# Final residual and RMS-norm phase merged into the expert block, with its buffers laid over the expert weights

A Trainium2 kernel in raw Bass, reviewed for correctness before it was run.

## The reference

~~~python
import jax, jax.numpy as jnp
from jax import lax
import numpy as np
D_MODEL = 2048
BATCH = 1
SEQ = 1024
DEPTH = 1
D_MIX = D_MODEL
D_CONV = D_MIX // 2
CONV_GROUPS = 8
CONV_WIDTH = 31
D_SSD = D_MIX - D_CONV
SSD_HEAD_DIM = 64
SSD_HEADS = D_SSD // SSD_HEAD_DIM
SSD_GROUPS = 2
SSD_STATE = 128
SSD_CONV_WIDTH = 4
SSD_CHUNK = 128
SSD_XBC = D_SSD + 2 * SSD_GROUPS * SSD_STATE
D_IN_TOTAL = 2 * D_CONV + D_SSD + SSD_XBC + SSD_HEADS
N_EXPERTS = 32
N_EXPERT_GROUPS = 8
EXPERTS_PER_GROUP = N_EXPERTS // N_EXPERT_GROUPS
TOP_K = 2
D_EXPERT = 512
MOE_BLOCK = 128
EPS = 1e-6
kernel_name = "hymba_conformer_ssd_grouped_moe_adaln"
def rms_norm(x, w):
    xf = x.astype(jnp.float32)
    y = xf * lax.rsqrt(jnp.mean(xf * xf, axis=-1, keepdims=True) + EPS)
    return (y * w.astype(jnp.float32)).astype(x.dtype)
def modulate(h, shift, scale):
    return h * (1 + scale[:, None, :]) + shift[:, None, :]
def causal_depthwise_conv(x, w, b):
    k, ch = w.shape
    y = lax.conv_general_dilated(
        x, w[:, None, :].astype(x.dtype), window_strides=(1,),
        padding=((k - 1, 0),), dimension_numbers=("NWC", "WIO", "NWC"),
        feature_group_count=ch)
    return y + b.astype(x.dtype)
def conformer_conv_group(a, g, dw_w, dw_b, ln_w, ln_b):
    u = a * jax.nn.sigmoid(g)
    u = causal_depthwise_conv(u, dw_w, dw_b)
    bsz, seq, ch = u.shape
    uf = u.astype(jnp.float32).reshape(bsz, seq, CONV_GROUPS, ch // CONV_GROUPS)
    mu = jnp.mean(uf, axis=-1, keepdims=True)
    var = jnp.mean(jnp.square(uf - mu), axis=-1, keepdims=True)
    uf = ((uf - mu) * lax.rsqrt(var + EPS)).reshape(bsz, seq, ch)
    uf = uf * ln_w.astype(jnp.float32) + ln_b.astype(jnp.float32)
    return jax.nn.silu(uf).astype(a.dtype)
def segsum(a):
    cs = jnp.cumsum(a, axis=-1)
    diff = cs[..., :, None] - cs[..., None, :]
    t = a.shape[-1]
    mask = jnp.tril(jnp.ones((t, t), dtype=bool))
    return jnp.where(mask, diff, -jnp.inf)
def ssd_chunked_scan(x, dt, a, bm, cm):
    bsz, seq, nh, hp = x.shape
    ng, ns = bm.shape[-2:]
    r = nh // ng
    q = SSD_CHUNK
    nc = seq // q
    xd = (x.astype(jnp.float32) * dt[..., None]).reshape(bsz, nc, q, ng, r, hp)
    da = (dt * a).reshape(bsz, nc, q, ng, r).transpose(0, 3, 4, 1, 2)
    bm = bm.astype(jnp.float32).reshape(bsz, nc, q, ng, ns)
    cm = cm.astype(jnp.float32).reshape(bsz, nc, q, ng, ns)
    da_cs = jnp.cumsum(da, axis=-1)
    decay_in = jnp.exp(segsum(da))
    cb = jnp.einsum("bclgn,bcsgn->bcgls", cm, bm)
    y_diag = jnp.einsum("bcgls,bgrcls,bcsgrp->bclgrp", cb, decay_in, xd)
    decay_states = jnp.exp(da_cs[..., -1:] - da_cs)
    states = jnp.einsum("bclgn,bgrcl,bclgrp->bcgrpn", bm, decay_states, xd)
    chunk_decay = jnp.exp(da_cs[..., -1])
    def step(h, inp):
        s_c, d_c = inp
        return h * d_c[..., None, None] + s_c, h
    h0 = jnp.zeros((bsz, ng, r, hp, ns), jnp.float32)
    _, prev = lax.scan(step, h0, (states.transpose(1, 0, 2, 3, 4, 5),
                                  chunk_decay.transpose(3, 0, 1, 2)))
    prev = prev.transpose(1, 0, 2, 3, 4, 5)
    y_off = jnp.einsum("bclgn,bcgrpn,bgrcl->bclgrp", cm, prev, jnp.exp(da_cs))
    return (y_diag + y_off).reshape(bsz, seq, nh, hp)
def ssd_group(z, xbc, dt_raw, conv_w, conv_b, a_log, dt_bias, d_skip, norm_w):
    bsz, seq, _ = z.shape
    gn = SSD_GROUPS * SSD_STATE
    xbc = jax.nn.silu(causal_depthwise_conv(xbc, conv_w, conv_b))
    xs = xbc[..., :D_SSD].reshape(bsz, seq, SSD_HEADS, SSD_HEAD_DIM)
    bm = xbc[..., D_SSD:D_SSD + gn].reshape(bsz, seq, SSD_GROUPS, SSD_STATE)
    cm = xbc[..., D_SSD + gn:].reshape(bsz, seq, SSD_GROUPS, SSD_STATE)
    dt = jax.nn.softplus(dt_raw.astype(jnp.float32) + dt_bias.astype(jnp.float32))
    a = -jnp.exp(a_log.astype(jnp.float32))
    y = ssd_chunked_scan(xs, dt, a, bm, cm)
    y = y + d_skip.astype(jnp.float32)[:, None] * xs.astype(jnp.float32)
    y = y.reshape(bsz, seq, D_SSD) * jax.nn.silu(z.astype(jnp.float32))
    yg = y.reshape(bsz, seq, SSD_GROUPS, D_SSD // SSD_GROUPS)
    yg = yg * lax.rsqrt(jnp.mean(yg * yg, axis=-1, keepdims=True) + EPS)
    return (yg.reshape(bsz, seq, D_SSD) * norm_w.astype(jnp.float32)).astype(z.dtype)
def grouped_route(h2d, w_router, router_bias):
    t = h2d.shape[0]
    s = jax.nn.sigmoid((h2d @ w_router).astype(jnp.float32))
    s_sel = s + router_bias.astype(jnp.float32)
    grp = s_sel.reshape(t, N_EXPERT_GROUPS, EXPERTS_PER_GROUP)
    grp_score = jnp.sum(lax.top_k(grp, TOP_K)[0], axis=-1)
    best = jnp.argmax(grp_score, axis=-1)
    keep = jnp.arange(N_EXPERT_GROUPS)[None, :] == best[:, None]
    masked = jnp.where(keep[..., None], grp, -jnp.inf).reshape(t, N_EXPERTS)
    _, idx = lax.top_k(masked, TOP_K)
    gw = jnp.take_along_axis(s, idx, axis=-1)
    gw = gw / jnp.sum(gw, axis=-1, keepdims=True)
    return idx, gw
def routed_experts(h2d, idx, gw, w_gate, w_up, w_down):
    t, d = h2d.shape
    n_assign = t * TOP_K
    e_flat = idx.reshape(n_assign)
    tok_flat = jnp.arange(n_assign) // TOP_K
    g_flat = gw.reshape(n_assign)
    order = jnp.argsort(e_flat)
    e_sorted, tok_sorted, g_sorted = e_flat[order], tok_flat[order], g_flat[order]
    counts = jnp.bincount(e_flat, length=N_EXPERTS)
    starts = jnp.cumsum(counts) - counts
    padded = ((counts + MOE_BLOCK - 1) // MOE_BLOCK) * MOE_BLOCK
    pends = jnp.cumsum(padded)
    pstarts = pends - padded
    dest = pstarts[e_sorted] + (jnp.arange(n_assign) - starts[e_sorted])
    n_blocks = n_assign // MOE_BLOCK + N_EXPERTS
    buf = jnp.zeros((n_blocks * MOE_BLOCK, d), h2d.dtype).at[dest].set(h2d[tok_sorted])
    block_expert = jnp.minimum(
        jnp.searchsorted(pends, jnp.arange(n_blocks) * MOE_BLOCK, side="right"),
        N_EXPERTS - 1)
    def expert_block(args):
        xb, e = args
        hb = jax.nn.silu(xb @ w_gate[e]) * (xb @ w_up[e])
        return hb @ w_down[e]
    out = lax.map(expert_block, (buf.reshape(n_blocks, MOE_BLOCK, d), block_expert))
    out = out.reshape(n_blocks * MOE_BLOCK, d)
    contrib = out[dest] * g_sorted[:, None].astype(out.dtype)
    return jnp.zeros((t, d), h2d.dtype).at[tok_sorted].add(contrib)
def hybrid_layer(x, c_act, w_mod, b_mod, norm1_w, w_in, conv_dw_w, conv_dw_b,
                 conv_ln_w, conv_ln_b, ssd_conv_w, ssd_conv_b, a_log, dt_bias,
                 d_skip, ssd_norm_w, w_out, norm2_w, w_router, router_bias,
                 w_gate, w_up, w_down):
    bsz, seq, d = x.shape
    mod = c_act @ w_mod + b_mod
    sh1, sc1, g1, sh2, sc2, g2 = jnp.split(mod, 6, axis=-1)
    h = modulate(rms_norm(x, norm1_w), sh1, sc1)
    proj = h @ w_in
    cuts = [D_CONV, 2 * D_CONV, 2 * D_CONV + D_SSD, 2 * D_CONV + D_SSD + SSD_XBC]
    conv_a, conv_g, z, xbc, dt_raw = jnp.split(proj, cuts, axis=-1)
    y_conv = conformer_conv_group(conv_a, conv_g, conv_dw_w, conv_dw_b, conv_ln_w, conv_ln_b)
    y_ssd = ssd_group(z, xbc, dt_raw, ssd_conv_w, ssd_conv_b, a_log, dt_bias, d_skip, ssd_norm_w)
    mix = jnp.concatenate([y_conv, y_ssd], axis=-1) @ w_out
    x = x + g1[:, None, :] * mix
    h = modulate(rms_norm(x, norm2_w), sh2, sc2).reshape(bsz * seq, d)
    idx, gw = grouped_route(h, w_router, router_bias)
    y = routed_experts(h, idx, gw, w_gate, w_up, w_down).reshape(bsz, seq, d)
    return x + g2[:, None, :] * y
def setup_inputs(seed: int = 0) -> dict:
    key = jax.random.key(seed)
    ks = jax.random.split(key, 26)
    f32 = jnp.float32
    n = lambda k, s, sc: jax.random.normal(k, s, f32) * sc
    gn = SSD_GROUPS * SSD_STATE
    dt0 = jnp.exp(jax.random.uniform(ks[13], (DEPTH, SSD_HEADS), f32)
                  * (np.log(0.1) - np.log(1e-3)) + np.log(1e-3))
    return {
        "x": n(ks[0], (BATCH, SEQ, D_MODEL), 1.0),
        "c": n(ks[1], (BATCH, D_MODEL), 1.0),
        "w_mod": n(ks[2], (DEPTH, D_MODEL, 6 * D_MODEL), 0.5 * D_MODEL ** -0.5),
        "b_mod": n(ks[3], (DEPTH, 6 * D_MODEL), 0.02),
        "norm1_w": 1.0 + n(ks[4], (DEPTH, D_MODEL), 0.02),
        "w_in": n(ks[5], (DEPTH, D_MODEL, D_IN_TOTAL), D_MODEL ** -0.5),
        "conv_dw_w": n(ks[6], (DEPTH, CONV_WIDTH, D_CONV), CONV_WIDTH ** -0.5),
        "conv_dw_b": n(ks[7], (DEPTH, D_CONV), 0.02),
        "conv_ln_w": 1.0 + n(ks[8], (DEPTH, D_CONV), 0.02),
        "conv_ln_b": n(ks[9], (DEPTH, D_CONV), 0.02),
        "ssd_conv_w": n(ks[10], (DEPTH, SSD_CONV_WIDTH, SSD_XBC), SSD_CONV_WIDTH ** -0.5),
        "ssd_conv_b": n(ks[11], (DEPTH, SSD_XBC), 0.02),
        "a_log": jnp.log(jax.random.uniform(ks[12], (DEPTH, SSD_HEADS), f32, 1.0, 16.0)),
        "dt_bias": dt0 + jnp.log(-jnp.expm1(-dt0)),
        "d_skip": 1.0 + n(ks[14], (DEPTH, SSD_HEADS), 0.02),
        "ssd_norm_w": 1.0 + n(ks[15], (DEPTH, D_SSD), 0.02),
        "w_out": n(ks[16], (DEPTH, D_MIX, D_MODEL), D_MIX ** -0.5),
        "norm2_w": 1.0 + n(ks[17], (DEPTH, D_MODEL), 0.02),
        "w_router": n(ks[18], (D_MODEL, N_EXPERTS), D_MODEL ** -0.5),
        "router_bias": n(ks[19], (N_EXPERTS,), 0.01),
        "w_gate": n(ks[20], (DEPTH, N_EXPERTS, D_MODEL, D_EXPERT), D_MODEL ** -0.5),
        "w_up": n(ks[21], (DEPTH, N_EXPERTS, D_MODEL, D_EXPERT), D_MODEL ** -0.5),
        "w_down": n(ks[22], (DEPTH, N_EXPERTS, D_EXPERT, D_MODEL), D_EXPERT ** -0.5),
        "final_norm_w": 1.0 + n(ks[23], (D_MODEL,), 0.02),
    }
def reference(x, c, w_mod, b_mod, norm1_w, w_in, conv_dw_w, conv_dw_b, conv_ln_w,
              conv_ln_b, ssd_conv_w, ssd_conv_b, a_log, dt_bias, d_skip, ssd_norm_w,
              w_out, norm2_w, w_router, router_bias, w_gate, w_up, w_down,
              final_norm_w):
    c_act = jax.nn.silu(c)
    for i in range(DEPTH):
        x = hybrid_layer(x, c_act, w_mod[i], b_mod[i], norm1_w[i], w_in[i],
                         conv_dw_w[i], conv_dw_b[i], conv_ln_w[i], conv_ln_b[i],
                         ssd_conv_w[i], ssd_conv_b[i], a_log[i], dt_bias[i],
                         d_skip[i], ssd_norm_w[i], w_out[i], norm2_w[i],
                         w_router, router_bias, w_gate[i], w_up[i], w_down[i])
    return rms_norm(x, final_norm_w)
_drawn_inputs = setup_inputs
def setup_inputs(seed=0):
    import zlib
    import numpy as np
    out = dict(_drawn_inputs(seed))
    spreads = {}
    factors = {'norm1_w': 3.723,
     'conv_dw_b': 13.842,
     'conv_ln_w': 21.635,
     'conv_ln_b': 23.286,
     'ssd_conv_b': 10.229,
     'd_skip': 51.264,
     'ssd_norm_w': 18.681,
     'final_norm_w': 8.13,
     'norm2_w': 4.422}
    for name, (base, spread) in spreads.items():
        noise = np.random.default_rng([zlib.crc32(name.encode()), seed]).standard_normal(out[name].shape)
        drawn = base * np.exp(spread * noise) if base else spread * noise
        out[name] = __import__('jax').numpy.asarray(drawn.astype(out[name].dtype))
    for name, factor in factors.items():
        out[name] = (out[name] * factor).astype(out[name].dtype)
    return out
~~~

## The kernel before

This version passed the check below.

Parts that the change does not touch are left out, as marked.

~~~python
from contextlib import ExitStack
import numpy as np
import concourse.bass as bass
from concourse import mybir
F32 = mybir.dt.float32
U32 = mybir.dt.uint32
I32 = mybir.dt.int32
F32R = mybir.dt.float32r
ALU = mybir.AluOpType
ACT = mybir.ActivationFunctionType
X = mybir.AxisListType.X
ds = bass.ds
P = 128
D = 2048
KT = D // P
SEQ = 1024
TT = SEQ // P
DC = 1024
DS = 1024
CT = DC // P
TAPS = 31
STAPS = 4
XBC = DS + 4 * P
XT = XBC // P
H = 16
HD = 64
COL_G, COL_Z, COL_XBC, COL_DT = DC, 2 * DC, 2 * DC + DS, 2 * DC + DS + XBC
E = 32
G = 8
FE = 512
FT = FE // P
BLK = 128
MAX_ITEMS = 2 * SEQ // BLK + E - 1
NI = MAX_ITEMS + 3
NONE = 8192
EPS = 1e-6
BIG = 1e30
V_TAP, V_CB, V_LNW, V_LNB, V_STAP, V_SB, V_SNW, V_D, NV = 0, 31, 32, 33, 34, 38, 39, 40, 41
# ... lines 39 to 45 left out
def hybrid_layer(nc, x, c, w_mod, b_mod, norm1_w, w_in, conv_dw_w, conv_dw_b, conv_ln_w, conv_ln_b,
# ... lines 47 to 51 left out
    def scratch(name, shape, dt=F32):
        return nc.dram_tensor(name, shape, dt, kind="Internal").ap()
# ... lines 54 to 65 left out
    def sem(name):
        assert name not in sems
        sems[name] = nc.alloc_semaphore(name=name)
# ... lines 69 to 73 left out
    def sb(stack, name, shape, dt=F32):
        return stack.enter_context(nc.sbuf_tensor(name, shape, dt))
# ... lines 76 to 79 left out
    with top:
        ps = top.enter_context(nc.psum_tensor("ps", [P, 8 * 512], F32))
# ... lines 82 to 99 left out
        NA, NB = CT, XT // 3
        ROWS, AHEAD = 3, 4
        with ExitStack() as st:
# ... lines 103 to 170 left out
            NPC = 2 * KT
# ... lines 172 to 182 left out
            def split_wait(eng, t):
                if by_vector(t):
                    eng.wait_ge(s_hld, (t - KT // 2) // 2 + 1)
                else:
                    eng.wait_ge(s_hlp, t + 1 if t < KT // 2 else KT // 2 + (t - KT // 2) // 2 + 1)
            with nc.Block() as block:
                @block.sync
                def _(sp):
                    for j in range(TT):
                        sp.dma_start(xin[:, j, :], x[j * P:(j + 1) * P, :]).then_inc(s_x[j], 16)
                    def first(k):
                        q, r = k // 3, k % 3
                        if q > 0:
                            sp.wait_ge(s_wsp[r], 1)
                        sp.dma_start(wraw_i[:, r, :, :], wi_v[:, 8 * q:8 * q + 8, ds((COL_G, 0, COL_Z)[r], P)]
                                     ).then_inc(s_w[r], 16)
# ... lines 199 to 214 left out
                    def load(r, q, col, it):
                        k = 2 * r + q
                        if not isinstance(col, int):
                            sp.lower_val(col * 4)
                        sp.wait_ge(s_wsp[k % 3], 2 * it + k // 3)
                        sp.dma_start(wraw_i[:, k % 3, :, :], wi_v[:, 8 * q:8 * q + 8, ds(col, P)]).then_inc(s_w[k % 3], 16)
                    with sp.Fori(1, NA) as it:
# ... lines 222 to 232 left out
                def _(pool):
# ... lines 234 to 238 left out
                    pool.memset(tris[:], 1.0).then_inc(s_const, 1)
                    pool.memset(epsc[:], EPS).then_inc(s_const, 1)
                    pool.memset(vecs[:], 0.0).then_inc(s_const, 1)
                    pool.wait_ge(s_const, 7)
# ... lines 243 to 271 left out
                def split_w(dve, k, it):
                    s = k % 3
                    dve.wait_ge(s_wr, 6 * it + k + 1)
                    dve.tensor_tensor(wil[:, s, :, :], wraw_i[:, s, :, :], wih[:, s, :, :].bitcast(F32),
                                      ALU.subtract).then_inc(s_wsp[s], 1)
                def proj(pe, r, it, halves=(0, 1)):
                    for q in halves:
                        s = (2 * r + q) % 3
                        first = isinstance(it, int) and it == 0
                        if first:
                            s = r
                            pe.wait_ge(s_wsp[s], q + 1)
                        else:
                            pe.wait_ge(s_wsp[s], 2 * it + (2 * r + q) // 3 + 1)
                        for k in range(8):
                            t = 8 * q + k
# ... lines 288 to 373 left out
                def act_square(act, n):
                    act.wait_ge(s_d, n)
                    act.wait_ge(s_ys, 16 * (n - 1))
                    act.activation(sq[:], dd[:], ACT.Square).then_inc(s_sq, 1)
                def act_sd(act, n):
                    act.wait_ge(s_var, n)
                    act.activation(sq[:], ps[:, 3072:4096], ACT.Sqrt, bias=epsc[:]).then_inc(s_sd, 1)
                def act_finish(act, n, tile):
                    act.wait_ge(s_nrm, n)
                    act.activation(sq[:], dd[:], ACT.Silu, scale=vecs[:, tile, V_LNW:V_LNW + 1].rearrange("p a b -> p (a b)"),
                                   bias=vecs[:, tile, V_LNB:V_LNB + 1].rearrange("p a b -> p (a b)")).then_inc(s_y, 1)
                    act.wait_ge(s_y, n)
                    act.dma_start(ycv_d[tile, :, :].rearrange("a p n -> (a p) n"), sq[:]).then_inc(s_ys, 16)
# ... lines 387 to 409 left out
                def act_xbc(act, r, it):
                    n = 3 * it + r
                    act.wait_ge(s_cb, n + 1)
                    act.wait_ge(s_xs, 16 * n)
                    act.activation(sg[:], acc[:], ACT.Silu).then_inc(s_xo, 1)
                    act.wait_ge(s_xo, n + 1)
                    act.dma_start(xbc_d[n, :, :], sg[:]).then_inc(s_xs, 16)
                @block.scalar
                def _(act):
# ... lines 419 to 431 left out
                    for g in range(2):
                        for j in range(4 * g, 4 * g + 4):
                            act.wait_ge(s_x[j], 16)
                            if j > 0:
                                act.wait_ge(s_sqd, j)
                            act.activation(junk[:], xin[:, j, :], ACT.Square, accum_out=ssq[:, j:j + 1]).then_inc(s_sqd, 1)
                        act.wait_ge(s_sqd, 4 * g + 4)
                        act.activation(std[:, 4 * g:4 * g + 4], ssq[:, 4 * g:4 * g + 4], ACT.Sqrt, bias=epsc[:],
                                       scale=1.0 / D).then_inc(s_std, 1)
                    for j in range(TT):
                        for q in range(4):
# ... lines 443 to 747 left out
        with ExitStack() as st:
# ... lines 749 to 777 left out
            LOOPED = TT - 2
# ... lines 779 to 784 left out
            with nc.Block() as block:
# ... lines 786 to 897 left out
                def _(act):
# ... lines 899 to 909 left out
                    def step(j, b, more=True):
                        act.wait_ge(s_yz, j + 1)
                        act.wait_ge(s_sum, j)
                        act.activation(ysq[:], yv[:], ACT.Square).then_inc(s_ysq, 1)
                        if more:
                            operands(j + 1, 1 - b)
                        act.wait_ge(s_sum, j + 1)
                        act.wait_ge(s_yf, j)
                        act.activation(rs[:].rearrange("p a b -> p (a b)"), ps[:, 3840:4096], ACT.Sqrt, bias=epsc[:],
                                       scale=1.0 / (4 * P)).then_inc(s_rs, 1)
                        act.wait_ge(s_yf, j + 1)
                        act.activation(toks(ysh, j), yn[:], ACT.Copy).then_inc(s_yh, 1)
# ... lines 922 to 927 left out
                N_OPER, N_OUT = 5, 6
# ... lines 929 to 1002 left out
        with ExitStack() as st:
# ... lines 1004 to 1031 left out
            KORD = list(range(CT, 2 * CT)) + list(range(CT))
            with nc.Block() as block:
# ... lines 1034 to 1080 left out
                def _(act):
# ... lines 1082 to 1093 left out
                    with act.Fori(0, 4) as n:
# ... lines 1095 to 1115 left out
                        for j in range(TT):
                            act.lower_val(n * (512 * 4))
                            act.wait_ge(s_res, TT * n + j + 1)
                            act.dma_start(x1_d[j * P:(j + 1) * P, ds(n * 512, 512)], xr[:, j, :]).then_inc(s_x1[j], 16)
                            act.wait_ge(s_sqp, TT * n + j)
                            act.activation(sqj[:], xr[:, j, :], ACT.Square,
                                           accum_out=ssqp[:, j, ds(n, 1)]).then_inc(s_sqp, 1)
                    for s in range(TT):
                        act.wait_ge(s_x1[s], 16 * 4)
                    act.wait_ge(s_ms3, 3 * 4 * 16)
                @block.vector
                def _(dve):
                    dve.memset(bmz[:], 0.0).then_inc(s_bz, 1)
# ... lines 1129 to 1139 left out
                    with dve.Fori(0, 4) as n:
# ... lines 1141 to 1143 left out
                        for v in range(3):
                            for q in range(KT // 2):
# ... lines 1146 to 1148 left out
                                if q == 0:
                                    dve.scalar_tensor_tensor(out=macc3[:, v, :], in0=w0, scalar=cact[:, 0:1], in1=bmz[:, v, :],
                                                             op0=ALU.mult, op1=ALU.add).then_inc(s_bu, 1)
                                    dve.wait_ge(s_bu, 3 * n + v + 1)
                                else:
                                    order(dve.scalar_tensor_tensor(out=macc3[:, v, :], in0=w0, scalar=cact[:, 2 * q:2 * q + 1],
                                                                   in1=macc3[:, v, :], op0=ALU.mult, op1=ALU.add))
# ... lines 1156 to 1159 left out
                        for j in range(TT):
                            if j < TT - 1:
                                dve.wait_ge(s_oa, (TT - 1) * n + j + 1)
                            else:
                                dve.wait_ge(s_wou[1], 8 * n + 8)
                            dve.wait_ge(s_res, TT * n + j)
# ... lines 1166 to 1169 left out
                            dve.tensor_tensor(xr[:, j, :], xr[:, j, :], tmp[:], ALU.add).then_inc(s_res, 1)
        ph23.close()
        g2row = sb(top, "g2row", [P, D])
        xf = sb(top, "xf", [P, 2, D])
        frow = sb(top, "frow", [P, D])
        ph24 = ExitStack()
        rex = sb(ph24, "rex", [P, TT, E])
        with ExitStack() as st:
            x1s = sb(st, "x1s", [P, TT, D])
# ... lines 1179 to 1187 left out
            MORD = (1, 0, 2)
# ... lines 1189 to 1195 left out
            s_h2s, s_scr = [sem(f"h2_stored{b}") for b in range(2)], sem("scale_row_ready")
            with nc.Block() as block:
                @block.sync
                def _(sp):
                    def x_tile(j):
                        if j >= 2:
                            sp.wait_ge(s_xt[j % 2], 16 * (j // 2))
                        sp.dma_start(x1s[:, j, :], x1_d[j * P:(j + 1) * P, :]).then_inc(s_xt[j % 2], 16)
                    for v in MORD[:2]:
                        sp.dma_start(mq[:, v, :], modq_d[v, :, :]).then_inc(s_mq[v], 16)
# ... lines 1206 to 1214 left out
                def _(act):
                    act.wait_ge(s_sq2, 1)
                    act.activation(std2[:], ssq2[:], ACT.Sqrt, bias=epsc[:], scale=1.0 / D).then_inc(s_std2, 1)
                    for n, dst in ((1, rows[:, 0, :]), (2, g2row[:])):
                        act.wait_ge(s_mr, n + 1)
                        act.activation(dst, ps[:, 2048 * (n % 2):2048 * (n % 2) + 2048], ACT.Copy).then_inc(s_mrd, 1)
                    with act.Fori(0, TT // 2) as i:
                        for b in range(2):
# ... lines 1223 to 1229 left out
                            act.activation(rex[:, ds(j, 1), :].rearrange("p a e -> p (a e)"), ps[:, 2048:2048 + E],
                                           ACT.Exp, scale=-1.0).then_inc(s_rex, 1)
                @block.gpsimd
                def _(pool):
# ... lines 1234 to 1238 left out
                    for b in range(2):
                        pool.wait_ge(s_h2s[b], 16 * (TT // 2))
                @block.vector
                def _(dve):
                    order = Order(dve, o_p4)
# ... lines 1244 to 1264 left out
                def _(pe):
# ... lines 1266 to 1275 left out
                    with pe.Fori(0, TT // 2) as i:
                        for b in range(2):
# ... lines 1278 to 1291 left out
                            last.then_inc(s_lg, 1)
        ph56 = ExitStack()
        NP, NRAW, NSPL = 12, 6, 4
        wraw = sb(ph56, "wraw", [P, NRAW, D])
        gix = sb(ph56, "gix", [P, NI], U32)
        oix = sb(ph56, "oix", [P, NI], U32)
        gws = sb(ph56, "gws", [P, NI])
        s_we = [sem(f"expert_w_loaded{s}") for s in range(NRAW)]
        we_g = w_gate.rearrange("e (p t) f -> e p t f", t=KT)
        we_u = w_up.rearrange("e (p t) f -> e p t f", t=KT)
        we_d = w_down.rearrange("e (p t) n -> e p t n", t=FT)
        GATE, UP, DOWN = 0, 1, 2
        STREAM = [(GATE, 1), (GATE, 2), (GATE, 3), (UP, 0), (UP, 1), (UP, 2), (UP, 3), (GATE, 0),
                  (DOWN, 0), (DOWN, 1), (DOWN, 2), (DOWN, 3)]
        NEXT_GATE = 7
        def load_piece(sp, e, kind, q, slot):
            e = ds(e, 1)
            if kind == DOWN:
                src = we_d[e, :, q, :].rearrange("a p n -> (a p) n")
            else:
                src = (we_g, we_u)[kind][e, :, 4 * q:4 * q + 4, :].rearrange("a p t f -> (a p) (t f)")
            sp.dma_start(wraw[:, slot, :], src).then_inc(s_we[slot], 16)
        with ExitStack() as st:
            def t3(name, a, b=None):
                return sb(st, name, [P, a] if b is None else [P, a, b])
            sgm, sel, msk, wv, o1, o2, ab = (t3(n, TT, E) for n in ("sgm", "sel", "msk", "wv", "o1", "o2", "ab"))
            q1, q2, q3, q4, gs, keep = (t3(n, TT, G) for n in ("q1", "q2", "q3", "q4", "gs", "keep"))
# ... lines 1319 to 1342 left out
            with nc.Block() as block:
                @block.sync
                def _(sp):
                    sp.dma_start(biasr[:], row_of(router_bias).broadcast_to((P, E))).then_inc(s_bi, 16)
                    load_piece(sp, 0, GATE, 0, 0)
                    for m in range(NRAW - 1):
                        load_piece(sp, 0, *STREAM[m], m + 1)
                    sp.wait_ge(s_tab, 1)
# ... lines 1351 to 1359 left out
                def _(pe):
# ... lines 1361 to 1368 left out
                    last.then_inc(s_ids, 1)
                @block.vector
                def _(dve):
                    order = Order(dve, o_p5)
                    tt = lambda o, a, b, op: order(dve.tensor_tensor(o, a, b, op))
                    ts = lambda o, a, s1, s2, p0, p1=None: order(
                        dve.tensor_scalar(o, a, s1, s2, p0, p1) if p1 is not None else dve.tensor_scalar(o, a, s1, s2, p0))
                    red = lambda o, a, op: order(dve.tensor_reduce(o, a, X, op))
                    dve.wait_ge(s_io, 3)
# ... lines 1378 to 1430 left out
                    for j in range(TT):
                        dst = tp[:, j + 1, :] if j < TT - 1 else cnt[:]
                        tt(dst, ps[:, 512 + E * j:512 + E * (j + 1)], tp[:, j, :], ALU.add)
                    tt(cmp8[:], cnt[:, :, None].broadcast_to((P, E, G)), thr[:, None, :].broadcast_to((P, E, G)), ALU.is_gt)
# ... lines 1435 to 1456 left out
                    ROW, NBLK, EXP, FIELD = range(4)
# ... lines 1458 to 1467 left out
                    tt(item[:], item[:], part[:, EXP, :], ALU.add)
                    tt(hot2[:], f128[:, None, 0:NI].broadcast_to((P, 2 * TT, NI)),
                       item[:, :, None].broadcast_to((P, 2 * TT, NI)), ALU.is_equal)
                    flat = lambda a: a[:].rearrange("p j k -> p (j k)")[:, :, None].broadcast_to((P, 2 * TT, NI))
                    tt(val[:, :, 0, :], hot2[:], flat(fid), ALU.mult)
                    dve.tensor_tensor(val[:, :, 1, :], hot2[:], flat(gw), ALU.mult).then_inc(s_hot, 1)
                    dve.wait_ge(s_ids, 1)
                    vid = ps[:, 1024:1024 + NI]
                    ts(oz[:], vid, 0.0, float(NONE + 1), ALU.is_equal, ALU.mult)
                    order(dve.scalar_tensor_tensor(out=oid[:], in0=vid, scalar=-1.0, in1=oz[:], op0=ALU.add, op1=ALU.add))
                    order(dve.tensor_copy(oix[:], oid[:]))
                    ts(oz[:], oid[:], float(SEQ) - 0.5, -float(SEQ), ALU.is_gt, ALU.mult)
                    tt(oid[:], oid[:], oz[:], ALU.add)
                    order(dve.tensor_copy(gix[:], oid[:]))
                    order(dve.tensor_copy(gws[:], ps[:, 1024 + NI:1024 + 2 * NI]))
        s_fr, s_xf = sem("final_w_loaded"), [sem(f"x1_reloaded{b}") for b in range(2)]
        with ExitStack() as st:
            whi = sb(st, "whi", [P, NSPL, D], F32R)
            wlo = sb(st, "wlo", [P, NSPL, D], F32R)
            xrow = sb(st, "xrow", [P, D])
            xhi = sb(st, "xhi", [P, KT, P], F32R)
            xlo = sb(st, "xlo", [P, KT, P], F32R)
            gsl = sb(st, "gsl", [P, FE])
            hb = sb(st, "hb", [P, FE])
            hhi = sb(st, "hhi", [P, FT, P], F32R)
            hlo = sb(st, "hlo", [P, FT, P], F32R)
            orow = sb(st, "orow", [P, D])
            tix = sb(st, "tix", [P, 1], U32)
            oixc = sb(st, "oixc", [P, 1], U32)
            pace = sb(st, "pace", [P, 1])
            s_wsp = [sem(f"expert_w_split{s}") for s in range(NRAW)]
            s_wu = [sem(f"expert_w_used{s}") for s in range(NSPL)]
            s_whi = sem("expert_w_rounded")
            s_xz, s_tix, s_oixc, s_xr2, s_xt2, s_xhi, s_xlo = (
                sem("rows_zeroed"), sem("row_index_ready"), sem("out_index_ready"), sem("rows_loaded"),
                sem("rows_transposed"), sem("rows_rounded"), sem("rows_split"))
            s_gs, s_hb, s_hbt, s_hhi, s_hlo, s_or, s_os = (
                sem("gate_silu"), sem("hidden_ready"), sem("hidden_transposed"), sem("hidden_rounded"),
                sem("hidden_split"), sem("out_rows_ready"), sem("out_rows_stored"))
            BANK_G, BANK_U, BANK_D, BANK_H, BANK_X = 0, 512, 1024, 3072, 3584
            XBANK = (BANK_X, BANK_H, BANK_X, BANK_X)
            def last_item(eng):
                return eng.value_load(nitems_d[0:1, 0:1], min_val=E - 1, max_val=MAX_ITEMS - 1)
            def expert(eng, i):
                return eng.value_load(items_d[ds(i, 1), 0:1], min_val=0, max_val=E - 1)
            def raw(m):
                return (m + 1) % NRAW
            def raw_turn(i, m):
                return i * (NP // NRAW) + (m + 1) // NRAW
            def spl(m):
                return (m + 1) % NSPL
            def spl_turn(i, m, last=False):
                return i * (NP // NSPL) + (m + 1) // NSPL - int(last and m > NEXT_GATE and spl(m) == spl(NEXT_GATE))
            with nc.Block() as block:
                @block.sync
                def _(sp):
                    n = last_item(sp)
                    for m in range(NRAW - 1, NP):
                        sp.wait_ge(s_wsp[raw(m)], raw_turn(0, m))
                        load_piece(sp, 1 if m == NEXT_GATE else 0, *STREAM[m], raw(m))
                    def loads(i, last=False):
                        e = expert(sp, i)
                        f = e if last else expert(sp, i + 1)
                        for v in (e, f):
                            sp.lower_val(v * (D * FE * 4))
                            sp.lower_val((v * (D * FE)) * 4)
                        for m in range(NP):
                            if not (last and m == NEXT_GATE):
                                sp.wait_ge(s_wsp[raw(m)], raw_turn(i, m))
                                load_piece(sp, f if m == NEXT_GATE else e, *STREAM[m], raw(m))
                    with sp.Fori(1, n) as i:
                        loads(i)
                    loads(n, last=True)
                    sp.dma_start(frow[:], bcast(final_norm_w, D)).then_inc(s_fr, 16)
                    for b in range(2):
                        sp.dma_start(xf[:, b, :], x1_d[b * P:(b + 1) * P, :]).then_inc(s_xf[b], 16)
                @block.gpsimd
                def _(pool):
                    def gather(i, col):
                        pool.tensor_copy(tix[:], col).then_inc(s_tix, 1)
                        pool.wait_ge(s_tix, i + 1)
                        pool.tensor_tensor(pace[:], ones[:, 0:1], ones[:, 0:1], ALU.mult)
                        pool.indirect_dma_start(out=xrow[:], out_offset=None, in_=h2_d[:, :],
                                                in_offset=bass.IndirectOffsetOnAxis(ap=tix[:], axis=0),
                                                bounds_check=x_rows, oob_is_err=False).then_inc(s_xr2, 16)
                    def scatter(i):
                        pool.wait_ge(s_or, i + 2)
                        pool.tensor_copy(oixc[:], oix[:, ds(i, 1)]).then_inc(s_oixc, 1)
                        pool.wait_ge(s_oixc, i + 1)
                        pool.tensor_tensor(pace[:], ones[:, 0:1], ones[:, 0:1], ALU.mult)
                        pool.indirect_dma_start(out=ybuf_d[:, :],
                                                out_offset=bass.IndirectOffsetOnAxis(ap=oixc[:], axis=0),
                                                in_=orow[:], in_offset=None,
                                                bounds_check=y_rows, oob_is_err=False).then_inc(s_os, 16)
                    x_rows = pool.value_load(nitems_d[0:1, 1:2], min_val=0, max_val=SEQ - 1)
                    y_rows = pool.value_load(nitems_d[0:1, 2:3], min_val=0, max_val=2 * SEQ - 1)
                    pool.memset(xrow[:], 0.0).then_inc(s_xz, 1)
                    pool.wait_ge(s_xz, 1)
                    gather(0, gix[:, 0:1])
                    pool.wait_ge(s_xt2, 4)
                    gather(1, gix[:, 1:2])
                    n = last_item(pool)
                    with pool.Fori(0, n) as i:
                        pool.wait_ge(s_xt2, 4 * i + 8)
                        gather(i + 2, gix[:, ds(i + 2, 1)])
                        scatter(i)
                    scatter(n)
                    pool.wait_ge(s_xr2, 16 * n + 32)
                    pool.wait_ge(s_os, 16 * n + 16)
                def transpose_group(pe, q):
                    for a in range(4):
                        last = pe.transpose(ps[:, XBANK[q] + a * P:XBANK[q] + (a + 1) * P],
                                            xrow[:].rearrange("p (m t) -> p t m", t=KT)[:, 4 * q + a, :], ident[:])
                    last.then_inc(s_xt2, 1)
                def columns(pe, m, kind, q, ks=range(4)):
                    bank = (BANK_G, BANK_U)[kind]
                    s = spl(m)
                    for k in ks:
                        t, w = 4 * q + k, slice(FE * k, FE * (k + 1))
                        dst = ps[:, bank:bank + FE]
                        pe.matmul(dst, xhi[:, t, :], whi[:, s, w], start=(t == 0), stop=False)
                        pe.matmul(dst, xhi[:, t, :], wlo[:, s, w], start=False, stop=False)
                        last = pe.matmul(dst, xlo[:, t, :], whi[:, s, w], start=False, stop=(t == KT - 1))
                    if ks[-1] == 3:
                        last.then_inc(s_wu[s], 1)
                @block.tensor
                def _(pe):
                    pe.wait_ge(s_xr2, 16)
                    for q in range(4):
                        if q >= 2:
                            pe.wait_ge(s_xlo, (1, 3)[q - 2])
                        transpose_group(pe, q)
                    pe.wait_ge(s_wsp[0], 1)
                    columns(pe, -1, GATE, 0)
                    def work(i, last=False):
                        for m, (kind, q) in enumerate(STREAM[:NEXT_GATE]):
                            pe.wait_ge(s_wsp[raw(m)], raw_turn(i, m) + 1)
                            if kind == GATE:
                                pe.wait_ge(s_xlo, 4 * i + q + 1)
# ... lines 1607 to 1612 left out
                        if not last:
                            pe.wait_ge(s_wsp[raw(m)], raw_turn(i, m) + 1)
                            pe.wait_ge(s_gs, i + 1)
                            pe.wait_ge(s_xlo, 4 * i + 5)
# ... lines 1617 to 1627 left out
                        for t in range(FT):
                            m = NEXT_GATE + 1 + t
                            s = spl(m)
                            pe.wait_ge(s_wsp[raw(m)], raw_turn(i, m) + 1)
                            for q in range(4):
                                dst, w = ps[:, BANK_D + 512 * q:BANK_D + 512 * q + 512], slice(512 * q, 512 * q + 512)
# ... lines 1634 to 1647 left out
                def round_w(act, i, m, last=False):
                    act.wait_ge(s_we[raw(m)], 16 * raw_turn(i, m) + 16)
                    if not (isinstance(i, int) and spl_turn(i, m) == 0):
                        act.wait_ge(s_wu[spl(m)], spl_turn(i, m, last))
                    act.activation(whi[:, spl(m), :], wraw[:, raw(m), :], ACT.Copy).then_inc(s_whi, 1)
                def round_rows(act, i, q):
                    act.wait_ge(s_xt2, 4 * i + q + 1)
# ... lines 1655 to 1657 left out
                def _(act):
# ... lines 1659 to 1663 left out
                    def work(i, last=False):
# ... lines 1665 to 1679 left out
                        act.activation(hhi[:].rearrange("p a b -> p (a b)"), ps[:, BANK_H:BANK_H + 512], ACT.Copy).then_inc(s_hhi, 1)
                        round_w(act, i, 11, last)
                        if not last:
                            round_w(act, i + 1, 0)
                            round_rows(act, i + 1, 3)
                            for m in range(1, 4):
                                round_w(act, i + 1, m)
                        act.wait_ge(s_wu[spl(11)], spl_turn(i, 11, last) + 1)
                        act.wait_ge(s_or, i + 1)
                        act.wait_ge(s_os, 16 * i)
                        act.activation(orow[:], ps[:, BANK_D:BANK_D + D], ACT.Copy, scale=gws[:, ds(i, 1)]).then_inc(s_or, 1)
                    n = last_item(act)
                    with act.Fori(0, n) as i:
                        work(i)
                    work(n, last=True)
                def split_w(dve, i, m, last=False):
                    dve.wait_ge(s_whi, i * NP + m + 2 - int(last and m > NEXT_GATE))
                    dve.tensor_tensor(wlo[:, spl(m), :], wraw[:, raw(m), :], whi[:, spl(m), :].bitcast(F32),
                                      ALU.subtract).then_inc(s_wsp[raw(m)], 1)
                def split_rows(dve, i, q):
                    dve.wait_ge(s_xhi, 4 * i + q + 1)
                    dve.tensor_tensor(xlo[:, 4 * q:4 * q + 4, :].rearrange("p a b -> p (a b)"), ps[:, XBANK[q]:XBANK[q] + 512],
                                      xhi[:, 4 * q:4 * q + 4, :].bitcast(F32).rearrange("p a b -> p (a b)"),
                                      ALU.subtract).then_inc(s_xlo, 1)
                @block.vector
                def _(dve):
                    dve.memset(orow[:], 0.0).then_inc(s_or, 1)
                    split_w(dve, 0, -1)
                    for q in range(4):
                        split_rows(dve, 0, q)
                    for m in range(4):
# ... lines 1711 to 1725 left out
                            split_rows(dve, i + 1, 2)
                        dve.wait_ge(s_hhi, i + 1)
                        dve.tensor_tensor(hlo[:].rearrange("p a b -> p (a b)"), ps[:, BANK_H:BANK_H + 512],
                                          hhi[:].bitcast(F32).rearrange("p a b -> p (a b)"), ALU.subtract).then_inc(s_hlo, 1)
                        split_w(dve, i, 10, last)
                        split_w(dve, i, 11, last)
                        if not last:
                            split_w(dve, i + 1, 0)
                            split_rows(dve, i + 1, 3)
                            for m in range(1, 4):
                                split_w(dve, i + 1, m)
                    n = last_item(dve)
                    with dve.Fori(0, n) as i:
                        work(i)
                    work(n, last=True)
        ph56.close()
        ph24.close()
        with ExitStack() as st:
            y1 = sb(st, "y1", [P, 3, D])
            y2 = sb(st, "y2", [P, 3, D])
            of = sb(st, "of", [P, 2, D])
            xs = sb(st, "xs", [P, TT - 2, D])
            junk3 = sb(st, "junk3", [P, D])
            ssq3 = sb(st, "ssq3", [P, TT])
            rst3 = sb(st, "rst3", [P, TT])
            s_y1 = [sem(f"y_loaded{b}") for b in range(3)]
            s_xs = [sem(f"x1_rest_loaded{b}") for b in range(TT - 2)]
            s_yg, s_sum3, s_sq3, s_std3, s_of3, o_p7 = (
                sem("y_combined"), sem("residual_combined"), sem("combined_squared"), sem("combined_std"),
                sem("final_ready"), sem("p7_order"))
            s_out = [sem(f"out_stored{b}") for b in range(2)]
            def x1_tile(j):
                return xf[:, j, :] if j < 2 else xs[:, j - 2, :]
            with nc.Block() as block:
                @block.sync
                def _(sp):
                    for j in range(TT):
                        b = j % 3
                        if j >= 3:
                            sp.wait_ge(s_sum3, j - 2)
                        sp.dma_start(y1[:, b, :], ybuf_d[j * P:(j + 1) * P, :]).then_inc(s_y1[b], 16)
                        sp.dma_start(y2[:, b, :], ybuf_d[SEQ + j * P:SEQ + (j + 1) * P, :]).then_inc(s_y1[b], 16)
                        if j >= 2:
                            sp.dma_start(xs[:, j - 2, :], x1_d[j * P:(j + 1) * P, :]).then_inc(s_xs[j - 2], 16)
                @block.scalar
                def _(act):
                    def square(j):
                        act.wait_ge(s_sum3, j + 1)
                        act.activation(junk3[:], x1_tile(j), ACT.Square, accum_out=ssq3[:, j:j + 1]).then_inc(s_sq3, 1)
                        act.wait_ge(s_sq3, j + 1)
                        act.activation(rst3[:, j:j + 1], ssq3[:, j:j + 1], ACT.Sqrt, bias=epsc[:], scale=1.0 / D).then_inc(s_std3, 1)
                    for j in range(TT):
                        square(j)
                        if j >= 1:
                            act.wait_ge(s_of3, j)
                            act.dma_start(out[(j - 1) * P:j * P, :], of[:, (j - 1) % 2, :]).then_inc(s_out[(j - 1) % 2], 16)
                    act.wait_ge(s_of3, TT)
                    act.dma_start(out[(TT - 1) * P:TT * P, :], of[:, (TT - 1) % 2, :]).then_inc(s_out[(TT - 1) % 2], 16)
                    for b in range(2):
                        act.wait_ge(s_out[b], 16 * (TT // 2))
                @block.vector
                def _(dve):
                    order = Order(dve, o_p7)
                    def combine(j):
                        b = j % 3
                        dve.wait_ge(s_y1[b], 32 * (j // 3) + 32)
                        order(dve.tensor_tensor(y1[:, b, :], y1[:, b, :], y2[:, b, :], ALU.add))
                        order(dve.tensor_tensor(y1[:, b, :], y1[:, b, :], g2row[:], ALU.mult))
                        if j < 2:
                            dve.wait_ge(s_xf[j], 16)
                        else:
                            dve.wait_ge(s_xs[j - 2], 16)
                        dve.tensor_tensor(x1_tile(j), x1_tile(j), y1[:, b, :], ALU.add).then_inc(s_sum3, 1)
                    def finish(j):
                        b = j % 2
                        dve.wait_ge(s_std3, j + 1)
                        order(dve.reciprocal(rst3[:, j:j + 1], rst3[:, j:j + 1]))
                        if j >= 2:
                            dve.wait_ge(s_out[b], 16 * (j // 2))
                        dve.scalar_tensor_tensor(out=of[:, b, :], in0=x1_tile(j), scalar=rst3[:, j:j + 1],
                                                 in1=frow[:], op0=ALU.mult, op1=ALU.mult).then_inc(s_of3, 1)
                    dve.wait_ge(s_fr, 16)
                    combine(0)
                    for j in range(1, TT):
                        combine(j)
                        finish(j - 1)
                    finish(TT - 1)
_INS = ["x", "c", "w_mod", "b_mod", "norm1_w", "w_in", "conv_dw_w", "conv_dw_b", "conv_ln_w", "conv_ln_b",
        "ssd_conv_w", "ssd_conv_b", "a_log", "dt_bias", "d_skip", "ssd_norm_w", "w_out", "norm2_w",
        "w_router", "router_bias", "w_gate", "w_up", "w_down", "final_norm_w"]
_OUT = (1, SEQ, D)
def kernel(**inputs):
    import concourse.bacc as bacc
    from concourse.bass_utils import run_bass_kernel_spmd
    nc = bacc.Bacc("TRN2", target_bir_lowering=False, num_devices=1)
    arrays, args = {}, []
    for name in _INS:
        a = np.ascontiguousarray(inputs[name])
        arrays[f"in_{name}_dram"] = a
        args.append(nc.dram_tensor(f"in_{name}_dram", a.shape, mybir.dt.from_np(a.dtype), kind="ExternalInput").ap())
    args.append(nc.dram_tensor("out_0_dram", _OUT, F32, kind="ExternalOutput").ap())
    hybrid_layer(nc, *args)
    r = run_bass_kernel_spmd(nc, [arrays], core_ids=[0])
    return r.results[0]["out_0_dram"]
~~~

## The change

The last phase (add the two expert outputs, scale by the gate row, add the residual, normalise, store) moves from its own block to the tail of the expert block. This removes a block boundary and lets the x1 reloads start while the last expert is still computing. The x1 tiles go into `wraw` slots as their last weight piece is split, and `y1`, `y2`, `of` and `junk3` are placed over `whi`, `wlo` and `xhi`. The add of the two expert rows moves from the Vector engine to GpSimd to shorten the Vector chain.

~~~diff
--- before.py
+++ after.py
@@ -1479,13 +1479,15 @@
                     ts(oz[:], oid[:], float(SEQ) - 0.5, -float(SEQ), ALU.is_gt, ALU.mult)
                     tt(oid[:], oid[:], oz[:], ALU.add)
                     order(dve.tensor_copy(gix[:], oid[:]))
                     order(dve.tensor_copy(gws[:], ps[:, 1024 + NI:1024 + 2 * NI]))
-        s_fr, s_xf = sem("final_w_loaded"), [sem(f"x1_reloaded{b}") for b in range(2)]
+        s_fr, s_xf = sem("final_w_loaded"), [sem(f"x1_reloaded{j}") for j in range(TT)]
         with ExitStack() as st:
+            w_at = (nc.sbuf_base + 31) // 32 * 32
             whi = sb(st, "whi", [P, NSPL, D], F32R)
             wlo = sb(st, "wlo", [P, NSPL, D], F32R)
             xrow = sb(st, "xrow", [P, D])
+            junk_at = (nc.sbuf_base + 31) // 32 * 32
             xhi = sb(st, "xhi", [P, KT, P], F32R)
             xlo = sb(st, "xlo", [P, KT, P], F32R)
             gsl = sb(st, "gsl", [P, FE])
             hb = sb(st, "hb", [P, FE])
@@ -1503,8 +1505,22 @@
                 sem("rows_transposed"), sem("rows_rounded"), sem("rows_split"))
             s_gs, s_hb, s_hbt, s_hhi, s_hlo, s_or, s_os = (
                 sem("gate_silu"), sem("hidden_ready"), sem("hidden_transposed"), sem("hidden_rounded"),
                 sem("hidden_split"), sem("out_rows_ready"), sem("out_rows_stored"))
+            y1 = nc.alloc_sbuf_tensor_at("y1", [P, 3, D], F32, offset=w_at)
+            y2 = nc.alloc_sbuf_tensor_at("y2", [P, 3, D], F32, offset=w_at + 12 * D)
+            of = nc.alloc_sbuf_tensor_at("of", [P, 2, D], F32, offset=w_at + 24 * D)
+            junk3 = nc.alloc_sbuf_tensor_at("junk3", [P, D], F32, offset=junk_at)
+            ssq3 = sb(st, "ssq3", [P, TT])
+            rst3 = sb(st, "rst3", [P, TT])
+            s_y1 = [sem(f"y_loaded{b}") for b in range(3)]
+            s_ya, s_sum3, s_sq3, s_std3, s_of3, o_p7 = (
+                sem("y_added"), sem("residual_combined"), sem("combined_squared"), sem("combined_std"),
+                sem("final_ready"), sem("p7_order"))
+            s_out = [sem(f"out_stored{b}") for b in range(2)]
+            FREED = (1, 6, 8, 9, 10, 11)
+            def x1_tile(j):
+                return xf[:, j, :] if j < 2 else wraw[:, (FREED[j - 2] + 1) % NRAW, :]
             BANK_G, BANK_U, BANK_D, BANK_H, BANK_X = 0, 512, 1024, 3072, 3584
             XBANK = (BANK_X, BANK_H, BANK_X, BANK_X)
             def last_item(eng):
                 return eng.value_load(nitems_d[0:1, 0:1], min_val=E - 1, max_val=MAX_ITEMS - 1)
@@ -1538,10 +1554,20 @@
                     with sp.Fori(1, n) as i:
                         loads(i)
                     loads(n, last=True)
                     sp.dma_start(frow[:], bcast(final_norm_w, D)).then_inc(s_fr, 16)
-                    for b in range(2):
-                        sp.dma_start(xf[:, b, :], x1_d[b * P:(b + 1) * P, :]).then_inc(s_xf[b], 16)
+                    for j in range(TT):
+                        if j >= 2:
+                            m = FREED[j - 2]
+                            sp.wait_ge(s_wsp[raw(m)], raw_turn(n, m) + 1)
+                        sp.dma_start(x1_tile(j), x1_d[j * P:(j + 1) * P, :]).then_inc(s_xf[j], 16)
+                    sp.wait_ge(s_os, 16 * n + 16)
+                    for j in range(TT):
+                        b = j % 3
+                        if j >= 3:
+                            sp.wait_ge(s_sum3, j - 2)
+                        sp.dma_start(y1[:, b, :], ybuf_d[j * P:(j + 1) * P, :]).then_inc(s_y1[b], 16)
+                        sp.dma_start(y2[:, b, :], ybuf_d[SEQ + j * P:SEQ + (j + 1) * P, :]).then_inc(s_y1[b], 16)
                 @block.gpsimd
                 def _(pool):
                     def gather(i, col):
                         pool.tensor_copy(tix[:], col).then_inc(s_tix, 1)
@@ -1573,8 +1599,11 @@
                         scatter(i)
                     scatter(n)
                     pool.wait_ge(s_xr2, 16 * n + 32)
                     pool.wait_ge(s_os, 16 * n + 16)
+                    for j in range(TT):
+                        pool.wait_ge(s_y1[j % 3], 32 * (j // 3) + 32)
+                        pool.tensor_tensor(y1[:, j % 3, :], y1[:, j % 3, :], y2[:, j % 3, :], ALU.add).then_inc(s_ya, 1)
                 def transpose_group(pe, q):
                     for a in range(4):
                         last = pe.transpose(ps[:, XBANK[q] + a * P:XBANK[q] + (a + 1) * P],
                                             xrow[:].rearrange("p (m t) -> p t m", t=KT)[:, 4 * q + a, :], ident[:])
@@ -1691,8 +1720,22 @@
                     n = last_item(act)
                     with act.Fori(0, n) as i:
                         work(i)
                     work(n, last=True)
+                    for j in range(TT):
+                        act.wait_ge(s_sum3, j + 1)
+                        if j >= 1:
+                            act.wait_ge(s_sq3, j)
+                        act.activation(junk3[:], x1_tile(j), ACT.Square, accum_out=ssq3[:, j:j + 1]).then_inc(s_sq3, 1)
+                        act.wait_ge(s_sq3, j + 1)
+                        act.activation(rst3[:, j:j + 1], ssq3[:, j:j + 1], ACT.Sqrt, bias=epsc[:], scale=1.0 / D).then_inc(s_std3, 1)
+                        if j >= 1:
+                            act.wait_ge(s_of3, j)
+                            act.dma_start(out[(j - 1) * P:j * P, :], of[:, (j - 1) % 2, :]).then_inc(s_out[(j - 1) % 2], 16)
+                    act.wait_ge(s_of3, TT)
+                    act.dma_start(out[(TT - 1) * P:TT * P, :], of[:, (TT - 1) % 2, :]).then_inc(s_out[(TT - 1) % 2], 16)
+                    for b in range(2):
+                        act.wait_ge(s_out[b], 16 * (TT // 2))
                 def split_w(dve, i, m, last=False):
                     dve.wait_ge(s_whi, i * NP + m + 2 - int(last and m > NEXT_GATE))
                     dve.tensor_tensor(wlo[:, spl(m), :], wraw[:, raw(m), :], whi[:, spl(m), :].bitcast(F32),
                                       ALU.subtract).then_inc(s_wsp[raw(m)], 1)
@@ -1737,66 +1780,14 @@
                     n = last_item(dve)
                     with dve.Fori(0, n) as i:
                         work(i)
                     work(n, last=True)
-        ph56.close()
-        ph24.close()
-        with ExitStack() as st:
-            y1 = sb(st, "y1", [P, 3, D])
-            y2 = sb(st, "y2", [P, 3, D])
-            of = sb(st, "of", [P, 2, D])
-            xs = sb(st, "xs", [P, TT - 2, D])
-            junk3 = sb(st, "junk3", [P, D])
-            ssq3 = sb(st, "ssq3", [P, TT])
-            rst3 = sb(st, "rst3", [P, TT])
-            s_y1 = [sem(f"y_loaded{b}") for b in range(3)]
-            s_xs = [sem(f"x1_rest_loaded{b}") for b in range(TT - 2)]
-            s_yg, s_sum3, s_sq3, s_std3, s_of3, o_p7 = (
-                sem("y_combined"), sem("residual_combined"), sem("combined_squared"), sem("combined_std"),
-                sem("final_ready"), sem("p7_order"))
-            s_out = [sem(f"out_stored{b}") for b in range(2)]
-            def x1_tile(j):
-                return xf[:, j, :] if j < 2 else xs[:, j - 2, :]
-            with nc.Block() as block:
-                @block.sync
-                def _(sp):
-                    for j in range(TT):
-                        b = j % 3
-                        if j >= 3:
-                            sp.wait_ge(s_sum3, j - 2)
-                        sp.dma_start(y1[:, b, :], ybuf_d[j * P:(j + 1) * P, :]).then_inc(s_y1[b], 16)
-                        sp.dma_start(y2[:, b, :], ybuf_d[SEQ + j * P:SEQ + (j + 1) * P, :]).then_inc(s_y1[b], 16)
-                        if j >= 2:
-                            sp.dma_start(xs[:, j - 2, :], x1_d[j * P:(j + 1) * P, :]).then_inc(s_xs[j - 2], 16)
-                @block.scalar
-                def _(act):
-                    def square(j):
-                        act.wait_ge(s_sum3, j + 1)
-                        act.activation(junk3[:], x1_tile(j), ACT.Square, accum_out=ssq3[:, j:j + 1]).then_inc(s_sq3, 1)
-                        act.wait_ge(s_sq3, j + 1)
-                        act.activation(rst3[:, j:j + 1], ssq3[:, j:j + 1], ACT.Sqrt, bias=epsc[:], scale=1.0 / D).then_inc(s_std3, 1)
-                    for j in range(TT):
-                        square(j)
-                        if j >= 1:
-                            act.wait_ge(s_of3, j)
-                            act.dma_start(out[(j - 1) * P:j * P, :], of[:, (j - 1) % 2, :]).then_inc(s_out[(j - 1) % 2], 16)
-                    act.wait_ge(s_of3, TT)
-                    act.dma_start(out[(TT - 1) * P:TT * P, :], of[:, (TT - 1) % 2, :]).then_inc(s_out[(TT - 1) % 2], 16)
-                    for b in range(2):
-                        act.wait_ge(s_out[b], 16 * (TT // 2))
-                @block.vector
-                def _(dve):
                     order = Order(dve, o_p7)
                     def combine(j):
-                        b = j % 3
-                        dve.wait_ge(s_y1[b], 32 * (j // 3) + 32)
-                        order(dve.tensor_tensor(y1[:, b, :], y1[:, b, :], y2[:, b, :], ALU.add))
-                        order(dve.tensor_tensor(y1[:, b, :], y1[:, b, :], g2row[:], ALU.mult))
-                        if j < 2:
-                            dve.wait_ge(s_xf[j], 16)
-                        else:
-                            dve.wait_ge(s_xs[j - 2], 16)
-                        dve.tensor_tensor(x1_tile(j), x1_tile(j), y1[:, b, :], ALU.add).then_inc(s_sum3, 1)
+                        dve.wait_ge(s_ya, j + 1)
+                        order(dve.tensor_tensor(y1[:, j % 3, :], y1[:, j % 3, :], g2row[:], ALU.mult))
+                        dve.wait_ge(s_xf[j], 16)
+                        dve.tensor_tensor(x1_tile(j), x1_tile(j), y1[:, j % 3, :], ALU.add).then_inc(s_sum3, 1)
                     def finish(j):
                         b = j % 2
                         dve.wait_ge(s_std3, j + 1)
                         order(dve.reciprocal(rst3[:, j:j + 1], rst3[:, j:j + 1]))
@@ -1809,8 +1800,10 @@
                     for j in range(1, TT):
                         combine(j)
                         finish(j - 1)
                     finish(TT - 1)
+        ph56.close()
+        ph24.close()
 _INS = ["x", "c", "w_mod", "b_mod", "norm1_w", "w_in", "conv_dw_w", "conv_dw_b", "conv_ln_w", "conv_ln_b",
         "ssd_conv_w", "ssd_conv_b", "a_log", "dt_bias", "d_skip", "ssd_norm_w", "w_out", "norm2_w",
         "w_router", "router_bias", "w_gate", "w_up", "w_down", "final_norm_w"]
 _OUT = (1, SEQ, D)
~~~

## The check

The check is the build for the chip, then a run in the instruction-level simulator with its race detector on. The run must end, and the outputs must be finite and agree with the reference within bounds. The ways it can end:

A. it passes
B. a data race: two accesses to the same memory (SBUF, PSUM or DRAM) that nothing orders, a PSUM bank conflict among them
C. a semaphore race: a wait that different increments can meet, or an increment or clear that is not ordered with a wait and can change what the wait sees
D. deadlock or hang: instructions wait on each other for ever, whether the build finds the cycle, the simulator stops, or the run times out
E. NaN or inf turns up in an output or on the way
F. wrong values: finite, but they differ from the reference by more than the check allows
G. a read of memory that was never written or still holds another tile's data, or an access out of bounds
H. the build refuses the kernel: no space, an operand or instruction that the hardware rules do not allow, or a check of the builder such as low-precision accumulation
I. the chip stops the program with an error

## The review, before the run

**Overlay geometry.** `whi` and `wlo` are 4·2048·4 = 32 KiB each per partition. `y1` covers bytes 0–24 KiB from `w_at`, `y2` 24–48 KiB (`12 * D` = 24576), and `of` 48–64 KiB. Together they end exactly where `wlo` ends. `junk3` is 8 KiB over `xhi` (16·128·4 = 8 KiB). `xrow`, still the target of the surplus gather n+1, is not covered.

**`y1`/`y2` loads against expert operands.** The loads follow `sp.wait_ge(s_os, 16 * n + 16)`. Scatters 0..n give exactly 16(n+1).
- The last scatter waits for `s_or` at n+2, from one memset plus n+1 ACT writes.
- ACT's last write waits for `s_wu[spl(11)]` at 3n+3. Slot 0 collects one prologue use, three per item, and two in the last item, so 3n+3 is its final value.
- The PE waited on `s_wsp` for every piece, and `split_w` incremented it after reading `whi` and writing `wlo`. ACT's rounding precedes that through `s_whi`.

All reads and writes of `whi`/`wlo` are therefore ordered before the loads. The same wait orders the `ybuf_d` reads after every scatter.

**`of` and `junk3`.** The first DVE write of `of` and the first ACT write of `junk3` come after `s_ya`/`s_sum3`. Those descend from `s_y1`, hence from `s_os`. PE and DVE reads of `xhi` are finished by then.

**x1 in `wraw`.** `FREED = (1, 6, 8, 9, 10, 11)` maps to slots 2, 1, 3, 4, 5, 0, all distinct. In the last item m=7 is skipped, so slot 2 is last used by m=1. The others are last used by 6, 8, 9, 10 and 11.

| slots | wait | increments available |
|---|---|---|
| 2 | 2n+1 | 2n+1 |
| 1, 3, 4, 5 | 2n+2 | 2n+2 |
| 0 | 2n+3 | 2n+3 (prologue included) |

Each wait equals the slot's final total, so it is reachable and cannot pass early. `split_w` is the last reader, and ACT's read precedes it through `s_whi`. Each `s_xf[j]` has a single DMA and a wait for 16.

**`y1` ring of three.** Two DMAs raise `s_y1[b]`, and Pool waits for `32 * (j // 3) + 32`, so both must land completely. The DMA page of the Trainium skill says that only the full count proves the data landed. Reload j waits for `s_sum3 >= j - 2`, meaning tile j-3 is consumed by DVE. Pool's read of `y2` precedes that through `s_ya`. No later load can help to satisfy an earlier wait.

**Deadlock.** SP issues tiles 0–2, then needs `s_sum3` ≥ 1, which `combine(0)` supplies. `combine(1)` precedes `finish(0)`, which needs `s_std3` ≥ 1 from ACT trip 0. ACT trip 1 waits for `s_of3` ≥ 1 after tile 1's square. `finish(2)` waits for `s_out[0]` ≥ 16, the store of tile 0 issued in ACT trip 1. The tail needs `s_of3` = 8 and 64 on each `s_out`, which four stores each supply.

**Same-engine hazards.** The multiply on `y1` goes through `order`. `finish` reads `x1_tile(j)` after `s_std3`, which follows `s_sum3`. ACT waits for `s_sq3` before the square root and before reusing `junk3`.

**Other items found safe.**
- The GpSimd add touches SBUF only, stays on the same partitions and is plain fp32, which the GPSIMD page of the Trainium skill allows. The arithmetic order is unchanged.
- `frow` is guarded by `s_fr`, and `g2row` was finished in an earlier block.
- The semaphore count is unchanged: six `s_xs` and `s_yg` leave; six more `s_xf` and `s_ya` arrive.
- Extra stack space is two small [P, 8] tensors.
- `ph56.close()` now follows the last use of `wraw`, and closing is still last-in, first-out.

**Least trust.** `nc.sbuf_base` and `alloc_sbuf_tensor_at` deserve the least trust. The overlay assumes that the base is the running allocation pointer, that tensors are rounded to 32 bytes, and that placed tensors may overlap live ones. A small rounding error would spill only into neighbours already idle by the chain above. A builder that refuses overlap would fail at build.

Chances: A 82%, B 5%, C 2%, D 2%, E 1%, F 2%, G 1%, H 4%, I 1%.

Forecast: A

## The result

The version passed the check. It also gave the right result on a Trainium2 chip.

## Which parts matter

Each of these was run through the same check:

- the change without its part at lines 1695 to 1695 (from `def split_w(dve, i, m, last=False):`) of the kernel before: deadlocked ("DeadlockException: Deadlock detected! / simulate(): machine quiescent with 11 timeline(s) still parked — deadlock: /   core 0 I-6488: parked on SemWait { wait: SyncWait { sync_type: semaphore, id: 221, ant_name: Some("residual_combined"), wait_mode: sem_ge_imm, wait_value: Some(3), wait_reg: None }, receive_overhead_ns: 0 }")
- the change without its part at lines 1741 to 1813 (from `ph56.close()`) of the kernel before: was refused by the build ("ValueError: Tensor name 'ssq3' already used (TensorDebugInfo(tensor_name='ssq3', format='NC', shape=VecI64([128, 8]))) /   line 1870, in kernel: hybrid_layer(nc, *args) /   line 1792, in hybrid_layer: ssq3 = sb(st, "ssq3", [P, TT])")

## Why

The version passed the check, so these orderings are read from the code. Only two parts were tested by leaving them out.

**Overlay on the expert operands.** `y1`, `y2` and `of` fill the 64 KiB of `whi` and `wlo`. The old block boundary kept the two phases apart. Now SP's line `sp.wait_ge(s_os, 16 * n + 16)` does so before the first load into them.
- Scatters 0 to n give exactly that count.
- The last scatter needs ACT's last `s_or`, and ACT waits there for `s_wu[spl(11)]` at 3n+3, the final value of slot 0.
- The split of piece 11 precedes its matmuls.

Without SP's wait, loads could overwrite weights in use and read `ybuf_d` before its rows land (not run). Pool's own wait on `s_os` does not hold SP back.

**x1 in `wraw`.** `FREED = (1, 6, 8, 9, 10, 11)` names the last piece to use each slot. The last item skips piece 7, so slot 2 ends with piece 1, at 2n+1 increments; `raw_turn(n, m) + 1` asks for 2n+1. Writing 7 in place of 1 would ask for 2n+2. That count never comes, and SP would park (not run). The increment sits on the subtract that reads `wraw`, and ACT's rounding precedes that subtract through `s_whi`.

**The ring of three.** SP reloads tile j only after `sp.wait_ge(s_sum3, j - 2)`, when DVE's `combine(j-3)` is done. Pool's read of `y2` comes before that through `s_ya`. A reload one tile earlier would write a slot that Pool or DVE may still be using (not run).

**The loop across engines.** The run without the part at line 1695 lacks ACT's tail and deadlocked, with a wait for `residual_combined` at 3.
- Holder: DVE runs `combine(0)`, `combine(1)`, then `finish(0)`, which first waits for `s_std3` at 1. Only the missing ACT lines raise it. `s_sum3` therefore stops at 2.
- Waiter: SP's loads for j = 3 and 4 need 1 and 2. Its load for j = 5 needs `j - 2` = 3 and parks.

SP waits for DVE, and DVE waits for ACT. With the tail present, ACT's trip j waits for `s_sum3` at j+1 and for its own `s_sq3` before it raises `s_std3`. From j = 2 on, the trip before it also waits for `s_of3` at j-1, which comes from `finish(j-2)`, and DVE issues that before `combine(j)`, so the chain advances. The message prints one of the 11 parked timelines; DVE's place follows from the code.

**The old block.** Keeping lines 1741 to 1813 was refused because `ssq3` was already used. The new phase replaces the old one under those names. That run says nothing about ordering.

**Not settled.** No run removed the `s_os` wait, the `FREED` waits or Pool's add, so their necessity is argued only. The pass shows that the overlaid allocations were accepted and that the check found no fault in them here, but not the allocator's general rounding rule. Some PE, ACT and DVE lines of the expert loop are left out, and no timing is shown.

## On a chip

The version also gave the right result on a Trainium2 chip, so the simulator pass is not the only support. One right result does not exclude an ordering that depends on timing. The case against one rests on the code: full-count waits on the DMA semaphores, which the skill's DMA page says are the only proof that all data has landed.

## The review in hindsight

The forecast was right. Two steps decided it. One was the table of final `s_wsp` counts per slot, which took account of the skipped piece 7. The other was the chain behind `s_os` that replaces the block boundary.

The deadlock paragraph was also borne out. It named `s_std3` from ACT as what lets `finish(0)` proceed, and the run without ACT's tail stopped with `residual_combined` short of 3.

One claim was loose: "A small rounding error would spill only into neighbours already idle by the chain above." The neighbour after `of` is `xrow`, which the surplus gather n+1 still writes, and the steps given for the `s_os` chain do not mention that gather. Pool's `pool.wait_ge(s_xr2, 16 * n + 32)` before its first add makes `xrow` idle, since `of` is written only after `s_ya`. The conclusion stands, but the line was not cited.

## What to carry to other kernels

When a phase moves into the tail of an earlier block and its buffers are laid over that block's operands, find, for each overlaid buffer, the wait or waits that now stand for the lost boundary. Follow them back to the last reader and writer of every covered byte. Compute each slot's final count with the last trip's skipped work taken out, because a wait one too high never ends. Then check that every engine in the new tail has its producer: the run without ACT's part stopped SP, two engines away.
